# A change to a kernel

A Trainium2 kernel in Tile. Each change is traced through the code before it is run; then its result is given, and at the end why.

## The inputs

From the reference program:

~~~python
D_MODEL = 1024
BATCH = 1
SEQ = 512
DEPTH = 1
CHUNK = 64
Q_BLOCK = 128
MEM_LEN = 256
MIX_WIDTH = D_MODEL
FOX_WIDTH = MIX_WIDTH // 2
FOX_HEAD_DIM = 64
FOX_HEADS = FOX_WIDTH // FOX_HEAD_DIM
GLA_WIDTH = MIX_WIDTH - FOX_WIDTH
GLA_HEADS = 4
GLA_VALUE_DIM = GLA_WIDTH // GLA_HEADS
GLA_KEY_DIM = GLA_VALUE_DIM // 2
GLA_KEY_WIDTH = GLA_HEADS * GLA_KEY_DIM
GLA_GATE_RANK = 16
GLA_TAU = 16.0
XATTN_HEADS = 4
XATTN_HEAD_DIM = D_MODEL // XATTN_HEADS
D_FF = 4 * D_MODEL
EPS = 1e-6
IN_SIZES = (FOX_WIDTH, FOX_WIDTH, FOX_WIDTH, FOX_HEADS,
            GLA_KEY_WIDTH, GLA_KEY_WIDTH, GLA_WIDTH, GLA_GATE_RANK, GLA_WIDTH)
IN_WIDTH = sum(IN_SIZES)
DEPTH_2 = 2
N_A_LAYERS = DEPTH_2 // 2
N_B_LAYERS = DEPTH_2 - N_A_LAYERS
CONV_WIDTH = 31
HEAD_DIM = 64
N_HEADS = D_MODEL // HEAD_DIM
N_KV_HEADS = N_HEADS // 4
GROUP = N_HEADS // N_KV_HEADS
WINDOW = 128
BLOCK = 128
N_BUCKETS = 32
MAX_DISTANCE = 128
D_FF_2 = -(-8 * D_MODEL // (3 * 256)) * 256
NEG_INF = -1e30
def setup_inputs(seed=0):
    out = dict(first_inputs(seed))
    for name, value in second_inputs(seed + 1).items():
        if name != "x":
            out[name + "_2"] = value
    return out
def setup_inputs(seed=0):
    import zlib
    import numpy as np
    out = dict(_drawn_inputs(seed))
    spreads = {}
    factors = {'fox_b_f': 2.769,
     'fox_q_norm_g': 8.0,
     'fox_k_norm_g': 8.0,
     'gla_b_gate': 8.0,
     'gla_out_norm_g': 6.251,
     'norm_xattn_g': 8.0,
     'norm_mem_g': 8.0,
     'xattn_q_norm_g': 8.0,
     'xattn_k_norm_g': 8.0,
     'norm_mlp_g': 3.053,
     'conv_b_pw1_2': 49.09,
     'conv_b_dw_2': 27.128,
     'conv_ln_b_2': 53.76,
     'conv_b_pw2_2': 33.712,
     'norm_kv_2': 28.008,
     'sinks_2': 32.184,
     'norm_ffn_2': 8.0,
     'conv_ln_g_2': 8.0,
     'rel_bias_2': 3.026}
    for name, (base, spread) in spreads.items():
        noise = np.random.default_rng([zlib.crc32(name.encode()), seed]).standard_normal(out[name].shape)
        drawn = base * np.exp(spread * noise) if base else spread * noise
        out[name] = __import__('jax').numpy.asarray(drawn.astype(out[name].dtype))
    for name, factor in factors.items():
        out[name] = (out[name] * factor).astype(out[name].dtype)
    return out
~~~

## The kernel

This version passes the check below. Parts that the changes do not touch are left out, as marked.

~~~python
import math
from contextlib import ExitStack
import numpy as np
import concourse.bass as bass
import concourse.tile as tile
from concourse import bass_utils, mybir
from concourse._compat import with_exitstack
F32 = mybir.dt.float32
F32R = mybir.dt.float32r
BF16 = mybir.dt.bfloat16
I32 = mybir.dt.int32
U8 = mybir.dt.uint8
# ... lines 13 to 17 left out
P = 128
D = 1024
S = 512
NT = D // P
# ... lines 22 to 27 left out
TAPS = 31
PAD = TAPS - 1
FQ, FK, FV, FF, GQ, GK, GV, GLR, GR = 0, 512, 1024, 1536, 1544, 1800, 2056, 2568, 2584
COLS = {}
_n = 0
for _name, _w in [
    ("g_mix", 8), ("g_xat", 8), ("g_mem", 8), ("g_mlp", 8), ("g_mix0", 8), ("g_mix1", 8),
    ("g_ffn0", 8), ("g_ffn1", 8), ("g_kv", 8), ("g_fin", 8), ("b_pw1", 16), ("b_dw", 8),
    ("ln_g", 8), ("ln_b", 8), ("b_pw2", 8), ("b_gate", 2), ("g_gla", 4), ("g_fq", 1),
    ("g_fk", 1), ("g_xq", 2), ("g_xk", 2), ("b_f", 1), ("sinks", 16), ("w_dw", 8 * TAPS),
    ("rel", 16), ("w_g2", 256),
]:
    COLS[_name] = (_n, _w)
    _n += _w
NCOL = _n
PAIRS = [(t, 4 + t) for t in range(4)] + [(8 + t, 12 + t) for t in range(4)]
HPERM = [h for pair in PAIRS for h in pair]
FBLK = [8, 7, 7]
PHASED = [4, 5, 6, 7]
# ... lines 47 to 52 stand in the diff
    ratio = np.log(np.maximum(d, 1).astype(np.float32) / np.float32(max_exact)) / np.float32(
        math.log(128 / max_exact))
    large = max_exact + (ratio.astype(np.float32) * np.float32(16)).astype(np.int32)
    b = np.where(d < max_exact, d, np.minimum(large, 31))
    oh = np.zeros((P, 384), np.float32)
    for dd in range(128):
        oh[b[dd], 255 - dd] = 1.0
    neg = np.full((P, 384), NEG, np.float32)
    neg[:, 128:256] = 0.0
    return oh, neg
def shape_constants():
    ident = np.eye(P, dtype=np.float32)
    ones = np.ones((P, P), np.float32)
    q = np.arange(P)
    causal = np.where(q[None, :] <= q[:, None], 0.0, NEG).astype(np.float32)
    glam = ((q[:, None] // 64 == q[None, :] // 64) & (q[:, None] <= q[None, :])).astype(np.float32)
    reset = np.ones((P, S), np.float32)
    reset[:, ::64] = 0.0
# ... lines 71 to 77 left out
    return np.concatenate([ident, ones, causal, glam, reset, sel, oh, neg], axis=1)
KC = {"ident": (0, 128), "ones": (128, 128), "causal": (256, 128), "glam": (384, 128),
      "reset": (512, 512), "sel": (1024, 8), "oh": (1032, 384), "neg": (1416, 384)}
PHASES = ["mix", "xattn", "mlp", "conv", "ffn0", "band", "ffn1"]
def weight_plan(phases):
    r = lambda a, n: list(range(a, a + n))
    fm = lambda w, cols, r0=0, nk=8: ("fm", w, r0, nk, cols)
    tm = lambda w, c0: [("tm", w, 0, 4, r(c0, 512)), ("tm", w, 512, 4, r(c0, 512))]
    plan = []
    for ph in phases:
        if ph == "mix":
            first = r(FF, 8) + [-1] * 24 + r(GLR, 16) + [-1] * 80
            cols = first + r(GK, 256) + r(GQ, 256) + r(GR, 512) + [-1] * 128
            plan += [fm("w_in", cols[i * 256:(i + 1) * 256]) for i in range(5)]
# ... lines 92 to 96 left out
        elif ph == "xattn":
            plan += [fm("xattn_wq", r(i * 256, 256)) for i in range(4)]
            plan += [fm("xattn_wo", r(i * 256, 256)) for i in range(4)]
        elif ph == "mlp":
# ... lines 101 to 103 left out
        elif ph == "conv":
            plan += [fm("conv_w_pw1_2", r(i * 128, 128) + r(D + i * 128, 128)) for i in range(8)]
            plan += [fm("conv_w_pw2_2", r(i * 256, 256)) for i in range(4)]
        elif ph in ("ffn0", "ffn1"):
            l = int(ph[-1])
            f = 0
            for n in FBLK:
                for j in range(f, f + n):
                    plan.append(fm(("ffn_w_up_2", l), r(j * 128, 128) + r(DFF2 + j * 128, 128)))
                plan += [fm(("ffn_w_down_2", l), r(i * 256, 256), f * P, n) for i in range(4)]
                f += n
        elif ph == "band":
# ... lines 116 to 120 left out
def pack_weights(inp, plan):
# ... lines 122 to 132 left out
    for u, (kind, w, r0, nk, cols) in enumerate(plan):
        a = get(w)
        a = a[qr] if kind == "fmperm" else a[r0:r0 + nk * P]
        c = np.array(cols)
# ... lines 137 to 140 left out
def pack_cols(inp):
# ... lines 142 to 159 left out
    put("b_dw", fmv(A("conv_b_dw_2")))
# ... lines 161 to 177 left out
def matrix_order():
    out = [(t, g, m) for t in PHASED for g in range(4) for m in range(NMAT)]
    return out + [(t, k) for t in sorted(CUT) for k in range(CUT[t][0])]
def pack_matrices(inp):
# ... lines 182 to 184 left out
    for n, key in enumerate(order):
        a = out[n // 16, :, n % 16, :]
        if len(key) == 2:
            i = np.arange(P)
            a[i, i] = w[key[1], key[0] * P:(key[0] + 1) * P]
            continue
# ... lines 191 to 198 left out
def drive(main, filler):
    due = 0.0
    for want in main:
        due += want
        while due > 0:
            step = next(filler, None)
# ... lines 205 to 209 left out
def drain(filler):
    for _ in filler:
        pass
class Builder:
    def __init__(self, ctx, tc, phases, xT, memT, wst, cst, kst, mat, out):
# ... lines 215 to 223 left out
        self.tp = pool("tmp", 10)
# ... lines 225 to 231 left out
    def nm(self, s):
        self.n += 1
        return f"{s}_{self.n}"
    def tmp(self, shape=None, dt=F32, name="t"):
        return self.tp.tile(shape or [P, S], dt, tag="t2k", name=self.nm(name))
    def small(self, shape, dt=F32, name="s"):
        return self.sp.tile(shape, dt, tag="small", name=self.nm(name), bufs=24)
    def bank(self, name="ps"):
        return self.pp.tile([P, S], F32, tag="ps", name=self.nm(name))
    def act_quad(self, name, halves=(0, 1)):
        a = {}
        for h in halves:
            for part in "HL":
                t = self.ap_.tile([P, 4, S], F32R, tag="a8", name=self.nm(name + part))
                a["q" + part, h] = t
                for k in range(4):
                    a[part, 4 * h + k] = t[:, k, :]
        return a
    @staticmethod
    def kt(a, part, k):
        return a[part, k]
    def col(self, name, i=0, n=1):
        o, w = COLS[name]
        return self.cst[:, o + i:o + i + n]
    def usize(self, u):
        kind, w, r0, nk, cols = self.plan[u]
        return nk, len(cols)
# ... lines 259 to 268 left out
    def open_unit(self):
        u = self.u_split
        nk, c = self.usize(u)
        H = self.wp.tile([P, 2048], F32R, tag="wH", name=self.nm("wH"))
        L = self.wp.tile([P, 2048], F32R, tag="wL", name=self.nm("wL"))
        view = lambda t: t[:, :nk * c].rearrange("p (k c) -> p k c", c=c)
        self.spl[u] = (view(H), view(L), nk)
        self.u_split += 1
        return H, L
    def split_cols(self, raw, H, L, s):
        self.nc.scalar.copy(H[:, s], raw[:, s])
        self.nc.vector.tensor_tensor(L[:, s], raw[:, s], H[:, s].bitcast(F32), ALU.subtract)
# ... lines 281 to 283 left out
    def split_high(self):
# ... lines 285 to 291 left out
        raw = self.raw.pop(u)
        H, L = self.open_unit()
        n = nk * c
        self.nc.scalar.copy(H[:, :n], raw[:, :n])
        self.low = lambda: self.nc.vector.tensor_tensor(L[:, :n], raw[:, :n], H[:, :n].bitcast(F32), ALU.subtract)
# ... lines 297 to 299 left out
    def unit(self, ahead=True):
        u = self.u_used
        while self.u_split <= u:
            self.split()
        self.u_used += 1
        while self.u_loaded <= u + 2 and self.u_loaded < len(self.plan):
            self.load()
        if ahead and self.u_split <= u + 1:
            self.split()
        return self.spl.pop(u)
# ... lines 310 to 314 left out
    def fm_steps(self, ps, W, ct, x, ks, first, last, n=S):
        H, L, nk = W
        cs = slice(ct * P, (ct + 1) * P)
        for k in ks:
            self.mm3(ps[:, :n], H[:, k, cs], L[:, k, cs], self.kt(x, "H", k)[:, :n],
                     self.kt(x, "L", k)[:, :n], k == first, k == last)
            yield 0.65
    def fm_gen(self, W, ct, x, done):
        nk = W[2]
        ps = self.bank("mm")
        yield from self.fm_steps(ps, W, ct, x, range(nk), 0, nk - 1)
        done(ps)
    def fm(self, W, ct, x):
        out = []
        drain(self.fm_gen(W, ct, x, out.append))
        return out[0]
    def tm_gen(self, x, nb, evac):
        banks = [self.bank("mm") for _ in range(nb)]
        for half in range(2):
            H, L, nk = self.unit()
# ... lines 335 to 343 left out
    def kouter(self, x, prepare):
        W = []
        ps = [self.bank("mm") for _ in range(4)]
        for k in range(4):
            prepare(k)
            if not W:
                W = [self.unit(), self.unit()] if self.u_used else self.first_units(2)
            for c in range(4):
                drain(self.fm_steps(ps[c], W[c // 2], c % 2, x, [k], 0, 7))
        for k in range(4, 8):
            prepare(k)
        return ps, lambda c: drain(self.fm_steps(ps[c], W[c // 2], c % 2, x, range(4, 8), 0, 7))
    def newton(self, v, n, out=None):
        nc = self.nc
        y = out if out is not None else self.small([P, n])
        i = self.small([P, n], I32)
        t = self.small([P, n])
        nc.vector.tensor_scalar(i, v.bitcast(I32), 1, None, ALU.arith_shift_right)
        nc.vector.tensor_scalar(y.bitcast(I32), i, -1, 0x5F3759DF, ALU.mult, ALU.add)
        for _ in range(3):
            nc.vector.tensor_tensor(t, y, y, ALU.mult)
            nc.vector.scalar_tensor_tensor(t, t, -0.5, v, ALU.mult, ALU.mult)
            nc.vector.scalar_tensor_tensor(y, t, 1.5, y, ALU.add, ALU.mult)
        return y
    def ssq_add(self, tiles_seen, src, n=S, eng=None):
        nc = self.nc
        if tiles_seen == 0:
            self.ssq = self.sp.tile([P, S], F32, tag="ssq", name=self.nm("ssq"), bufs=2)
            nc.scalar.activation(self.ssq[:, :n], src, AF.Square)
        else:
            q = self.tmp(name="sq")
            nc.scalar.activation(q[:, :n], src, AF.Square)
            (eng or nc.gpsimd).tensor_tensor(self.ssq[:, :n], self.ssq[:, :n], q[:, :n], ALU.add)
    def token_sums(self, src, n=S):
        nb = n // P
        ps = self.bank()
        for j in range(nb):
            self.nc.tensor.matmul(ps[:, j:j + 1], lhsT=src[:, j * P:(j + 1) * P], rhs=self.ones[:, 0:1],
                                  start=True, stop=True)
        return ps[:, :nb]
    def rms_col(self, n=S):
        nc = self.nc
        nb = n // P
        s = self.token_sums(self.ssq, n)
        v = self.small([P, nb])
        nc.vector.tensor_scalar(v, s, 1.0 / D, EPS, ALU.mult, ALU.add)
# ... lines 390 to 392 left out
    def diagonal(self, r, nb):
        dg = self.tmp([P, nb, P], name="dg")
# ... lines 395 to 397 left out
    def spread_ps(self, dg, nb):
        ps = self.bank()
        self.nc.tensor.matmul(ps[:, :nb * P], lhsT=self.ones, rhs=dg.rearrange("p a b -> p (a b)"), start=True,
# ... lines 401 to 409 left out
    def split_gain(self, x, k, src, gcol, n=S):
        H, L = self.kt(x, "H", k)[:, :n], self.kt(x, "L", k)[:, :n]
        self.nc.scalar.activation(H, src, AF.Copy, scale=gcol)
        self.nc.vector.scalar_tensor_tensor(L, src, gcol, H.bitcast(F32), ALU.mult, ALU.subtract)
    def split_ap(self, H, L, src):
        self.nc.scalar.copy(H, src)
        self.nc.vector.tensor_tensor(L, src, H.bitcast(F32), ALU.subtract)
    def split_plain(self, x, k, src):
        self.split_ap(x["H", k], x["L", k], src)
    def add_h(self, t, ps, bias=None):
        nc = self.nc
        if bias is None:
            nc.vector.tensor_tensor(self.h[:, t, :], ps, self.h[:, t, :], ALU.add)
        else:
            nc.vector.scalar_tensor_tensor(self.h[:, t, :], ps, bias, self.h[:, t, :], ALU.add, ALU.add)
    def finish_h(self, t):
        if t == 0 and self.gnext:
            self.x = self.act_quad("x")
        if self.gnext:
            self.split_gain(self.x, t, self.h[:, t, :], self.col(self.gnext, t))
            self.ssq_add(t, self.h[:, t, :])
        elif self.phases[-1] == "ffn1":
            self.ssq_add(t, self.h[:, t, :], eng=self.nc.vector)
            self.nc.scalar.activation(self.h[:, t, :], self.h[:, t, :], AF.Copy, scale=self.col("g_fin", t))
    def first_units(self, n):
        us = []
        for u in range(n):
            us.append(self.spl.pop(u))
            self.u_used += 1
        return us
    def build(self):
# ... lines 441 to 443 left out
        cols = COLS["w_g2"][0]
        self.cst = self.cp.tile([P, cols], F32, name="cst")
        self.kst = self.cp.tile([P, 256], F32, name="kst")
        self.h = self.hp.tile([P, NT, S], F32, name="h")
        self.ident = self.kst[:, 0:128]
        self.ones = self.kst[:, 128:256]
# ... lines 450 to 452 left out
        for u in range(2):
            raws.append(self.wp.tile([P, 2048], F32, tag="raw", name=self.nm("raw")))
        self.u_loaded = 2
        for k in range(0, NT, 2):
# ... lines 457 to 463 left out
        nc.scalar.dma_start(out=self.cst[:, o:], in_=self.cst_d[:, o:cols])
# ... lines 465 to 467 left out
        def prepare(k):
            if k in self.prepared:
                return
            self.prepared.add(k)
# ... lines 472 to 500 left out
    def project(self, y, bias=None, early=None):
# ... lines 502 to 512 left out
        def rest(done_ks):
# ... lines 514 to 526 left out
        self.nc.scalar.activation(o, ps, AF.Copy, scale=r)
# ... lines 528 to 553 left out
        nc.scalar.activation(a, a, AF.Exp, scale=-1.0)
# ... lines 555 to 558 left out
    def ph_mix(self, ph):
# ... lines 560 to 607 left out
        pre, rest = self.project(y)
# ... lines 609 to 613 left out
        for _ in range(12):
# ... lines 615 to 620 left out
    def fox(self, qk, fv, sel, chl, idb, cab, y):
# ... lines 622 to 624 left out
        def scores(i):
# ... lines 626 to 628 left out
            rs, cs = slice(j * 64, j * 64 + 64), slice(j * 64, j * 64 + 40)
# ... lines 630 to 666 left out
    def gla_front(self, pool, chl, E):
# ... lines 668 to 676 left out
        W = {}
# ... lines 678 to 708 left out
        for t in range(2):
# ... lines 710 to 713 left out
            bc.append(pool.tile([P, S], F32, name=f"bc{t}"))
# ... lines 715 to 719 left out
        for t in range(2):
# ... lines 721 to 731 left out
            dl = self.tmp([P, 8, 64], name="dl")
            nc.gpsimd.tensor_tensor(dl, bv[:, :, 63:64].to_broadcast([P, 8, 64]), bv, ALU.subtract)
            nc.scalar.activation(dl, dl, AF.Exp, scale=1.0 / 16)
            k2 = dl.rearrange("p c s -> p (c s)")
            nc.vector.tensor_tensor(k2, gk, k2, ALU.mult)
            nc.scalar.activation(dec[:, t, :], bv[:, :, 63], AF.Exp, scale=1.0 / 16)
            k2s.append(k2)
        sg = T([P, 4, S], "sg")
        for t in range(4):
# ... lines 741 to 745 left out
            zz = self.tmp(name="zz")
            nc.vector.tensor_tensor(zz, ps, rb, ALU.mult)
            nc.scalar.activation(sg[:, t, :], zz, AF.Silu)
        gv = self.ap_.tile([P, 4, S], F32, tag="a8", name="gv")
        drain(self.tm_gen(x, 4, lambda b, ps: nc.scalar.activation(gv[:, b, :], ps, AF.Copy, scale=r[:, b:b + 1])))
        E.update(r=r, kd=kd, qd=qd, k2t=k2t, dec=dec, sg=sg, gv=gv)
    def gla_back(self, pool, gm, E):
# ... lines 753 to 758 left out
        def scores(bp, j):
# ... lines 760 to 762 left out
            ps = self.bank().rearrange("p (a t c) -> p a t c", a=2, t=2)
# ... lines 764 to 769 left out
        def state(c):
            b, rs = c // 2, slice((c % 2) * 64, (c % 2) * 64 + 64)
            ps = self.bank()
# ... lines 773 to 775 left out
            for t in range(2):
                for j in range(2):
# ... lines 778 to 781 left out
                    else:
                        nc.vector.scalar_tensor_tensor(sprev[hs, t, c + 1, :], sprev[hs, t, c, :],
                                                       dec[hs, t, c:c + 1], src, ALU.mult, ALU.add)
# ... lines 785 to 790 left out
        for bp in range(2):
            oo = [self.tmp([P, 2, 2, P], name="oo") for _ in range(2)]
            for j in range(2):
                rs = slice(j * 64, j * 64 + 64)
                ps = self.bank().rearrange("p (a t c) -> p a t c", a=2, t=2)
# ... lines 796 to 813 left out
        for h in range(4):
            ps = self.bank()
            for b in range(4):
                nc.tensor.transpose(ps[:, b * P:(b + 1) * P], on[b][:, h * P:(h + 1) * P], self.ident)
            t = self.tmp(name="yt")
            nc.vector.scalar_tensor_tensor(t, ps, self.col("g_gla", h), sg[:, h, :], ALU.mult, ALU.mult)
            self.split_plain(y, 4 + h, t)
            yield 1.0
    def softmax(self, ps, n):
        nc = self.nc
        m, s = self.small([P, 1]), self.small([P, 1])
        nc.vector.reduce_max(m, ps, axis=AX.X, negate=True)
        p = self.tmp(name="p")
# ... lines 827 to 830 left out
    def memory_kv(self):
        nc = self.nc
        keep = self.ssq
        raw = []
        for i in range(4):
            t = self.tmp([P, 2, M], name="mem")
            nc.scalar.dma_start(out=t, in_=self.memT[:, 2 * i:2 * i + 2, :])
            raw.append(t)
        mx = {}
        for part in "HL":
            t = self.ap_.tile([P, 8, M], F32R, tag="a8", name=self.nm("mx"))
            for k in range(8):
                mx[part, k] = t[:, k, :]
        for k in range(8):
            src = raw[k // 2][:, k % 2, :]
            self.split_gain(mx, k, src, self.col("g_mem", k), M)
            self.ssq_add(k, src, M)
        gqk = self.px.tile([P, 2], F32, name="gqk")
        nc.vector.tensor_tensor(gqk, self.col("g_xq", 0, 2), self.col("g_xk", 0, 2), ALU.mult)
# ... lines 850 to 853 left out
        def put(rows):
            def ev(b, ps):
                if rm[0] is None:
                    rm[0] = self.rms_col(M)
                rows.append(self.tm_rows(ps, rm[0][:, b:b + 1]))
            return ev
        rows = [[], []]
        def turn(g):
            for b in range(2):
                ps = self.transposes(rows[g][b])
                for j in range(2):
                    nc.scalar.activation(kx[:, 4 * g + j:4 * g + 4:2, b * P:(b + 1) * P], ps[:, j::2, :], AF.Copy,
                                         scale=gqk[:, j:j + 1])
        for g in range(2):
            yield from self.tm_gen(mx, 2, put(rows[g]))
            self.head_norm(rows[g], 2, 256)
        for g in range(2):
            yield from self.tm_gen(mx, 2, lambda b, ps: nc.scalar.activation(
                vx[:, b, g * S:(g + 1) * S], ps, AF.Copy, scale=rm[0][:, b:b + 1]))
            turn(g)
        self.ssq = keep
    def ph_xat(self, ph):
# ... lines 876 to 880 left out
        with tc.tile_pool(name="p3", bufs=2) as pool:
# ... lines 882 to 884 left out
            def queries(hd):
                W = self.unit()
# ... lines 887 to 889 left out
                for i in range(2):
                    def done(ps):
                        nc.scalar.copy(q[:, i, :], ps)
                        s = self.tmp(name="xsq")
                        nc.scalar.activation(s, ps, AF.Square)
                        sq.append(s)
                    yield from self.fm_gen(W, i, x, done)
# ... lines 897 to 900 left out
                nc.vector.tensor_tensor(sq[0], sq[0], sq[1], ALU.add)
                st[hd] = sq[0]
            def factors(hd):
                sm = self.token_sums(st[hd])
                v = self.small([P, 4])
                nc.vector.tensor_tensor(v, sm, r2, ALU.mult)
                nc.vector.tensor_scalar(v, v, 1.0 / 256, EPS, ALU.mult, ALU.add)
# ... lines 908 to 912 left out
            def scores(hd, bp):
                q, rq = qs[hd], rqs[hd]
                ps = self.bank("xs").rearrange("p (a b) -> p a b", b=M)
# ... lines 916 to 920 left out
                m, s = self.small([P, 2]), self.small([P, 2])
                nc.vector.reduce_max(m, ps, axis=AX.X, negate=True)
                nc.vector.tensor_tensor(m, m, rq[:, 2 * bp:2 * bp + 2], ALU.mult)
                p = self.tmp([P, 2, M], name="xp")
                for j in range(2):
                    b = 2 * bp + j
                    nc.scalar.activation(p[:, j, :], ps[:, j, :], AF.Exp, bias=m[:, j:j + 1],
                                         scale=rq[:, b:b + 1], accum_out=s[:, j:j + 1])
# ... lines 929 to 931 left out
            def turn(hd, bp):
                p = probs.pop((hd, bp))
                ps = self.bank("xt").rearrange("p (k a b) -> p k a b", k=2, a=2)
# ... lines 935 to 937 left out
                pt = self.tmp([P, 2, 2, P], name="xpt")
                (nc.vector.tensor_copy if bp else nc.scalar.copy)(pt, ps)
                pts[hd, bp] = pt.rearrange("p k a b -> p k (a b)")
            def values(hd, bp):
                pt = pts.pop((hd, bp))
                if bp == 0:
                    pos[hd] = [self.bank("xo") for _ in range(2)]
# ... lines 945 to 965 left out
            pre, rest = self.project(y)
# ... lines 967 to 969 left out
            rest(range(6))
    def ph_mlp(self, ph):
# ... lines 972 to 974 left out
        for fb in range(4):
            hid = self.act_quad("hid")
            for u in range(4):
                W = self.unit()
                for i in range(2):
                    ps = self.fm(W, i, x)
                    if rb is None:
                        rb = self.rms_late()
                    t = self.tmp(name="u")
                    nc.vector.scalar_tensor_tensor(t, ps, 0.0, rb, ALU.max, ALU.mult)
                    nc.scalar.activation(t, t, AF.Square)
# ... lines 986 to 989 left out
    def down(self, hid, last):
        for u in range(4):
            W = self.unit()
            for i in range(2):
                t = 2 * u + i
                self.add_h(t, self.fm(W, i, hid))
                if last:
                    self.finish_h(t)
    def ph_ffn(self, ph):
# ... lines 999 to 1001 left out
        for bi, n in enumerate(FBLK):
            hid = self.act_quad("hid")
            for j in range(n):
                W = self.unit()
                pg = self.fm(W, 0, x)
                if rb is None:
                    rb = self.rms_late()
                g = self.tmp(name="g")
                nc.vector.tensor_tensor(g, pg, rb, ALU.mult)
                nc.scalar.activation(g, g, AF.Silu)
                nc.gpsimd.tensor_tensor(g, g, rb, ALU.mult)
                pu = self.fm(W, 1, x)
# ... lines 1014 to 1016 left out
    def ph_con(self, ph):
        nc, tc = self.nc, self.tc
        x = self.x
        with tc.tile_pool(name="pc", bufs=1) as pool:
            ys = [pool.tile([P, S], F32, name=f"cy{t}x") for t in range(NT)]
            wd = lambda t, k: self.col("w_dw", t * TAPS + k)
            glus, side, other, pcs, xs, es, mats = {}, {}, {}, {}, {}, {}, []
            place = {key: n for n, key in enumerate(matrix_order())}
            direct = [t for t in range(NT) if t not in PHASED]
            W_ = 4 * (P + NMAT - 1)
            def load_matrices(n):
                for _ in range(n):
                    if len(mats) < self.mat.shape[0]:
                        m = self.ap_.tile([P, 16, P], F32, tag="a8", name=self.nm("mat"))
                        nc.sync.dma_start(out=m, in_=self.mat[len(mats)])
                        mats.append(m)
# ... lines 1033 to 1045 left out
            def phased(t):
                ps = pcs[t] = self.bank("pc")
                for g in range(4):
                    for m in range(NMAT):
                        nc.tensor.matmul(ps[:, g * P:(g + 1) * P], lhsT=matrix(t, g, m), rhs=xs[t][:, g, m:m + P],
                                         start=m == 0, stop=m == NMAT - 1)
            def from_phases(t):
                e = self.tmp(name="ce")
                nc.scalar.copy(e, pcs.pop(t))
                d = self.dp.tile([P, S], F32, name=f"qh{t}x")
                nc.sync.dma_start(out=d, in_=e)
                eb = es[t] = self.tmp([P, 4, P], name="cf")
                for g in range(4):
                    nc.sync.dma_start(out=eb[32 * g:32 * g + 32],
                                      in_=bass.AP(d.tensor, d.offset + g * P, [[S, 32], [32 * S, 4], [1, P]]))
            def reorder(t):
                nc.scalar.activation(ys[t].rearrange("p (q r) -> p q r", r=4),
                                     es.pop(t).rearrange("p r q -> p q r"), AF.Identity, bias=self.col("b_dw", t))
            def tap(t, k):
                return glus[t][:, 2 + k:2 + k + S]
            def diagonals(t):
                pc = pcs[t] = self.bank("pc")
# ... lines 1068 to 1070 left out
            def products(t):
                acc = []
                ks = range(CUT[t][1], TAPS)
                for n, k in enumerate(ks):
                    pr = pool.tile([P, S], F32, tag="cyb" if n < 2 else "cpr", name=self.nm("cpr"),
                                   bufs=4 if n < 2 else 3)
                    nc.scalar.activation(pr, tap(t, k), AF.Copy, scale=wd(t, k))
                    if n < 2:
                        acc.append(pr)
                    else:
                        nc.gpsimd.tensor_tensor(acc[n % 2], acc[n % 2], pr, ALU.add)
                    if k == ks[-1]:
                        nc.gpsimd.tensor_tensor(acc[0], acc[0], acc[1], ALU.add)
                        side[t] = acc[0]
                    yield
            def chains(t):
                y = ys[t]
                y3 = other[t] = pool.tile([P, S], F32, tag="cyc", name=self.nm("cyc"), bufs=2)
                dst, have = [y, y3], [False, False]
                for n, k in enumerate(range(*CUT[t])):
                    c = n % 2
                    if have[c]:
                        nc.vector.scalar_tensor_tensor(dst[c], tap(t, k), wd(t, k), dst[c], ALU.mult, ALU.add)
                    elif c:
                        nc.vector.tensor_scalar(y3, tap(t, k), wd(t, k), None, ALU.mult)
                    else:
                        nc.vector.tensor_scalar(y, tap(t, k), wd(t, k), self.col("b_dw", t), ALU.mult, ALU.add)
                    have[c] = True
                    yield
            def merge(t):
                y = ys[t]
                nc.vector.tensor_tensor(y, y, other.pop(t), ALU.add)
                if t in pcs:
                    nc.vector.tensor_tensor(y, y, pcs.pop(t), ALU.add)
                nc.vector.tensor_tensor(y, y, side.pop(t), ALU.add)
# ... lines 1106 to 1108 left out
            def fill(steps):
                for which, n in zip(queues, steps):
                    while n > 0 and which["at"] < min(len(ready), merged[0] + 2):
                        if "gen" not in which:
                            which["gen"] = which["make"](ready[which["at"]])
                        if next(which["gen"], which) is which:
# ... lines 1115 to 1121 left out
            def means(t):
                nc.tensor.matmul(mean, lhsT=self.ones, rhs=ys[t], start=not summed, stop=len(summed) == NT - 1)
                summed.append(t)
# ... lines 1125 to 1133 left out
            def phased_last(t):
                for g in range(4):
                    if g % 2 == 0:
                        ps = self.bank("pc")
                    pg = ps[:, g % 2 * P:g % 2 * P + P]
                    for m in range(NMAT):
                        nc.tensor.matmul(pg, lhsT=matrix(t, g, m), rhs=xs[t][:, g, m:m + P],
                                         start=m == 0, stop=m == NMAT - 1)
                    yield
                    gs = slice(32 * g, 32 * g + 32)
                    for r in range(4):
                        rs = slice(32 * r, 32 * r + 32)
                        nc.vector.scalar_tensor_tensor(ys[t][gs, r::4], pg[rs], self.col("b_dw", t)[gs],
                                                       m0[rs, r::4], ALU.add, ALU.subtract)
            def open_gates(u, W):
                ahead = self.u_split <= self.u_used
                if ahead:
                    self.split_high()
                pa, pg = gates.pop(u)
                a, g = self.tmp(name="ca"), self.tmp(name="cg")
# ... lines 1154 to 1159 stand in the diff
                    nc.vector.scalar_tensor_tensor(glu, a, self.col("b_pw1", u), g, ALU.add, ALU.mult)
                    gather(u)
                elif u in PHASED:
                    glu = glus[u] = padded("glu")
                    view = lambda v: v.rearrange("p (q r) -> p r q", r=4)
                    o = glu.rearrange("p (r q) -> p r q", r=4)
                    nc.gpsimd.memset(o[:, :, :NMAT - 1], 0.0)
                    nc.vector.scalar_tensor_tensor(o[:, :, NMAT - 1:], view(a), self.col("b_pw1", u), view(g),
                                                   ALU.add, ALU.mult)
                    to_phases(u)
                else:
                    glu = glus[u] = padded("glu")
                    nc.gpsimd.memset(glu[:, :W_ - S], 0.0)
                    nc.vector.scalar_tensor_tensor(glu[:, W_ - S:], a, self.col("b_pw1", u), g, ALU.add, ALU.mult)
                    ready.append(u)
                fill(FILL["gate"])
                if ahead:
                    self.split_low()
                fill(FILL["rest"])
            def spread(col):
                dg = self.tmp([P, 4, P], name="dg")
                for j in range(4):
                    if j % 2:
                        nc.scalar.activation(dg[:, j, :], self.ident, AF.Copy, scale=col[:, j:j + 1])
                    else:
                        nc.vector.tensor_scalar(dg[:, j, :], self.ident, col[:, j:j + 1], None, ALU.mult)
                return self.spread_ps(dg, 4)
            yy = self.act_quad("yc")
            def front(t):
                y = ys[t]
                nc.vector.tensor_tensor(y, y, R, ALU.mult)
                nc.vector.tensor_tensor(y, y, dR, ALU.subtract)
                nc.scalar.activation(y, y, AF.Silu, bias=self.col("ln_b", t), scale=self.col("ln_g", t))
                nc.scalar.copy(yy["H", t], y)
# ... lines 1194 to 1202 stand in the diff
                            continue
                        if s in ok and s not in done["phased"]:
                            phased(s)
                            done["phased"].append(s)
                        elif s in done["phased"] and s not in done["from"]:
# ... lines 1208 to 1216 stand in the diff
                    if t == 0:
                        rb = self.rms_late()
                    gates[t] = pa, self.fm(W, 1, x)
                    if t == 0:
                        if self.u_split <= self.u_used:
                            self.split()
                        continue
                    if t < 3:
# ... lines 1225 to 1284 stand in the diff
                nc.vector.tensor_tensor(q, s1[:, :4], s1[:, :4], ALU.mult)
                nc.vector.scalar_tensor_tensor(v, s1[:, 4:], EPS, q, ALU.add, ALU.subtract)
                r = self.newton(v, 4)
                R = spread(r)
                nc.vector.tensor_tensor(dr, s1[:, :4], r, ALU.mult)
                dR = spread(dr)
                ps4 = [self.bank("mm") for _ in range(4)]
                for t in range(NT + 1):
                    if t < NT:
                        front(t)
                    if t > 0:
                        back(t - 1)
                        if t <= 4:
                            for c in range(4):
                                drain(self.fm_steps(ps4[c], W[c // 2], c % 2, yy, [t - 1], 0, 7))
            for t in range(NT):
                if t < 4:
                    drain(self.fm_steps(ps4[t], W[t // 2], t % 2, yy, range(4, 8), 0, 7))
                    ps = ps4[t]
                else:
                    if t % 2 == 0:
                        W2 = self.unit()
                    ps = self.fm(W2, t % 2, yy)
                self.add_h(t, ps, self.col("b_pw2", t))
                self.finish_h(t)
    def rel_table(self):
        nc = self.nc
        oh, ng = self.tmp([P, 384], name="oh"), self.tmp([P, 384], name="ng")
        nc.scalar.dma_start(out=oh, in_=self.kst_d[:, KC["oh"][0]:KC["oh"][0] + 384])
        nc.scalar.dma_start(out=ng, in_=self.kst_d[:, KC["neg"][0]:KC["neg"][0] + 384])
        ps = self.bank()
        o = COLS["rel"][0]
        nc.tensor.matmul(ps[:16, :384], lhsT=self.cst[:32, o:o + 16], rhs=oh[:32, :], start=True, stop=True)
        t = self.tmp([P, 384], name="rt")
        nc.vector.tensor_tensor(t[:16, :], ps[:16, :384], ng[:16, :], ALU.add)
# ... lines 1320 to 1322 left out
    def ph_ban(self, ph):
        nc, tc = self.nc, self.tc
        xkv = self.x
        with tc.tile_pool(name="p8", bufs=1) as pool:
# ... lines 1327 to 1330 left out
            W = self.unit()
            ps = [self.fm(W, i, xkv) for i in range(2)]
            for k in range(NT):
                self.split_gain(xq, k, self.h[:, k, :], self.col("g_mix1", k))
            r = self.rms_col()
            nc.scalar.dma_start(out=bias, in_=self.rel_table())
            H, L, _ = self.unit()
            for b in range(4):
                pv = self.bank("mm")
# ... lines 1340 to 1346 left out
                nc.scalar.activation(vv[:, b, :], pv[:, :M], AF.Copy, scale=r[:, b:b + 1])
# ... lines 1348 to 1350 left out
            def queries(u):
                W = self.unit()
                q = pool.tile([P, 2, S], F32, tag="q", name=self.nm("q"), bufs=2)
                qs[u] = q
                for i in range(2):
                    yield from self.fm_gen(W, i, xq, lambda ps: nc.scalar.copy(q[:, i, :], ps))
            drain(queries(0))
            y = {}
            pre, rest = self.project(y)
# ... lines 1360 to 1367 left out
            def main():
                for i in range(n + 3):
# ... lines 1370 to 1383 left out
                    while want > 0:
                        s = next(fill[cur[0]], None)
# ... lines 1386 to 1392 left out
            rest(range(4))
    def band_scores(self, st, item, qs, kk, bias, r8):
# ... lines 1395 to 1403 left out
        ps = self.bank("bs").rearrange("p (a b) -> p a b", b=M)
# ... lines 1405 to 1407 left out
        s = self.tmp([P, 2, M], name="bs")
        nc.vector.scalar_tensor_tensor(s[:, :, k0:], ps[:, :, k0:], r8[:, b:b + 1], bias[:, hs, k0:],
                                       ALU.mult, ALU.add)
        m, e, d = self.small([P, 2]), self.small([P, 2]), self.small([P, 2])
# ... lines 1412 to 1415 left out
        nc.vector.tensor_tensor(e, sink, m, ALU.subtract)
# ... lines 1417 to 1420 left out
        nc.vector.tensor_tensor(d, d, e, ALU.add)
# ... lines 1422 to 1424 left out
    def band_turn(self, st, item):
        nc = self.nc
        u, b, j = item
        s = st["probs"].pop(item)
        kbs = [1] if b == 0 else [0, 1]
        ps = self.bank("bt").rearrange("p (k a b) -> p k a b", k=2, a=2)
# ... lines 1431 to 1433 left out
        pt = self.tmp([P, 2, 2, P], name="bpt")
        (nc.vector.tensor_copy if j else nc.scalar.copy)(pt[:, kbs[0]:], ps[:, kbs[0]:])
        st["pts"][item] = pt.rearrange("p k a b -> p k (a b)")
    def band_values(self, st, item, vv, y):
        nc = self.nc
        u, b, j = item
        pt = st["pts"].pop(item)
# ... lines 1441 to 1443 left out
        if j == 0:
            st["po"][u, b] = self.bank("bo")
# ... lines 1446 to 1460 left out
def pack(inputs, phases):
    f = np.float32
    fmx = lambda a, n: np.ascontiguousarray(np.asarray(a)[0].T.reshape(NT, P, n).transpose(1, 0, 2))
# ... lines 1464 to 1471 left out
def program(arrays, phases):
    import concourse.bacc as bacc
    nc = bacc.Bacc("TRN2", target_bir_lowering=False, num_devices=1)
    args = [nc.dram_tensor(n, a.shape, mybir.dt.from_np(a.dtype), kind="ExternalInput").ap()
            for n, a in arrays.items()]
    args.append(nc.dram_tensor("out_0_dram", (P, NT, S), F32, kind="ExternalOutput").ap())
# ... lines 1478 to 1486 left out
~~~

## The check

Each version is built for the chip and then run in the instruction-level simulator with its race detector on. The run must end, and the outputs must be finite and agree with the reference within bounds. A version can fail by a data race, a semaphore race, a deadlock, NaN or inf, wrong values, a read of memory that it has not written, or a refusal by the build. The simulator fills memory that was never written with NaN and refuses most reads of bytes that still belong to an earlier tile. Tile gives a tile its slot at its first write; tiles of one tag take their slots in the order in which the code first writes them, while other ready work may be reordered; a deadlock over slots is found when the kernel is built.

## Change 1, to the kernel above

~~~diff
--- before.py
+++ after.py
@@ -47,6 +47,7 @@
 CUT = {0: (0, 18), 1: (0, 18), 2: (0, 18), 3: (0, 18)}
 FILL = {"sigmoid": (2, 2), "gate": (2, 2), "rest": (5, 4), "tail": (5, 4)}
 NMAT = 9
+BASE = [0, 1, 2, 4]
 def t5_bucket_onehot():
     max_exact = 16
     d = np.arange(128)
@@ -1154,6 +1155,8 @@
                 nc.vector.tensor_tensor(g, pg, rb, ALU.mult)
                 nc.vector.tensor_tensor(a, pa, rb, ALU.mult)
                 nc.scalar.activation(g, g, AF.Sigmoid, bias=self.col("b_pw1", 8 + u))
+                if u == NT - 1:
+                    nc.scalar.activation(self.small([P, 1]), self.ones[:, 0:1], AF.Silu)
                 fill(FILL["sigmoid"] if u < NT - 1 else (1, 0))
                 if u == NT - 1:
                     glu = glus[u] = self.tmp(name="glu")
@@ -1194,9 +1197,8 @@
             def back(t):
                 nc.vector.tensor_tensor(yy["L", t], ys[t], yy["H", t].bitcast(F32), ALU.subtract)
             last = NT - 1
-            early = [t for t in range(NT) if t < last - 1]
             with tc.manual_schedule():
-                done = {"phased": [], "from": [], "reorder": []}
+                done = {"phased": [], "from": [], "base": []}
                 def phase_steps(ok):
                     for s in PHASED:
                         if s == last:
@@ -1208,9 +1210,9 @@
                             from_phases(s)
                             done["from"].append(s)
                             load_matrices(3)
-                        elif s in done["from"] and s not in done["reorder"]:
+                        elif s in done["from"] and s in BASE and s not in done["base"]:
                             reorder(s)
-                            done["reorder"].append(s)
+                            done["base"].append(s)
                 for t in range(NT):
                     W = self.unit(ahead=False)
                     pa = self.fm(W, 0, x)
@@ -1225,60 +1227,67 @@
                         load_matrices(2)
                     open_gates(t - 1, W)
                     phase_steps(range(t - 1))
-                phase_steps([last - 2])
+                for s in PHASED:
+                    if s < last - 1 and s not in done["phased"]:
+                        phased(s)
+                        done["phased"].append(s)
                 open_gates(last, W)
+                W = [self.unit(ahead=False), self.unit(ahead=False)]
                 load_matrices(9)
+                mean, sums = self.bank("cm"), self.bank("cs")
+                sum0, m0, sdev, ssq = (self.tmp(name="cy") for _ in range(4))
+                add = lambda o, a, b: nc.gpsimd.tensor_tensor(o, a, b, ALU.add)
+                add(sum0, ys[BASE[0]], ys[BASE[1]])
+                for t in BASE[2:]:
+                    add(sum0, sum0, ys[t])
+                nc.tensor.matmul(mean, lhsT=self.ones, rhs=sum0, start=True, stop=True)
+                nc.scalar.activation(m0, mean, AF.Copy, scale=1.0 / (P * len(BASE)))
                 phased(last - 1)
-                W = [self.unit(ahead=False), self.unit(ahead=False)]
-                sum0 = self.tmp(name="cy")
-                n0 = 0
-                def presum(t):
-                    nonlocal n0
-                    if n0 == 1:
-                        nc.gpsimd.tensor_tensor(sum0, ys[first], ys[t], ALU.add)
-                    elif n0 > 1:
-                        nc.gpsimd.tensor_tensor(sum0, sum0, ys[t], ALU.add)
-                    n0 += 1
-                first = direct[0]
+                seen = []
+                def square(t):
+                    q = self.tmp(name="cq")
+                    nc.scalar.activation(q, ys[t], AF.Square)
+                    return q
+                def stats(t):
+                    q = square(t)
+                    seen.append(q)
+                    if len(seen) > 1:
+                        add(ssq, seen[0] if len(seen) == 2 else ssq, q)
                 for s in PHASED:
                     if s < last and s not in done["from"]:
                         from_phases(s)
                         done["from"].append(s)
+                for t in BASE:
+                    nc.gpsimd.tensor_tensor(ys[t], ys[t], m0, ALU.subtract)
                 while merged[0] < len(direct):
                     fill(FILL["rest"])
-                for t in direct:
-                    presum(t)
-                for t in early:
-                    if t in PHASED:
-                        if t not in done["reorder"]:
-                            reorder(t)
-                        presum(t)
+                rest = [t for t in direct if t not in BASE]
+                for t in rest:
+                    nc.vector.tensor_tensor(ys[t], ys[t], m0, ALU.subtract)
+                for t in BASE + rest:
+                    stats(t)
                 outs = phased_last(last)
                 next(outs)
-                mean = self.bank("cm")
-                nc.tensor.matmul(mean, lhsT=self.ones, rhs=sum0, start=True, stop=True)
-                m0 = self.tmp(name="cm")
-                nc.scalar.activation(m0, mean, AF.Copy, scale=1.0 / (P * len(early)))
-                sums = self.bank("cs")
-                cols = [(j, w) for j in range(4) for w in range(2)]
-                def stats(t):
-                    q = self.tmp(name="cq")
-                    nc.scalar.activation(q, ys[t], AF.Square)
-                    for j, w in cols:
-                        nc.tensor.matmul(sums[:, 4 * w + j:4 * w + j + 1], lhsT=(ys[t], q)[w][:, j * P:(j + 1) * P],
-                                         rhs=self.ones[:, 0:1], start=t == 0 and j + w == 0,
-                                         stop=t == last and j + w == 4)
-                for t in range(last):
-                    if t == last - 1:
-                        reorder(t)
-                    nc.vector.tensor_tensor(ys[t], ys[t], m0, ALU.subtract)
-                    if t % 2 == 1:
-                        next(outs, None)
-                    if t >= 2:
-                        stats(t - 2)
+                next(outs)
+                n = 0
+                for t in PHASED[:-1]:
+                    if t in BASE:
+                        continue
+                    view = lambda v: v.rearrange("p (q r) -> p q r", r=4)
+                    nc.vector.scalar_tensor_tensor(view(ys[t]), es.pop(t).rearrange("p r q -> p q r"),
+                                                   self.col("b_dw", t), view(m0), ALU.add, ALU.subtract)
+                    next(outs, None)
+                    stats(t)
+                    rest.append(t)
+                add(sdev, ys[rest[0]], ys[rest[1]])
+                for t in rest[2:]:
+                    add(sdev, sdev, ys[t])
                 drain(outs)
-                for t in range(last - 2, NT):
-                    stats(t)
+                q = square(last)
+                for i, (part, w) in enumerate(((sdev, 0), (ssq, 1), (ys[last], 0), (q, 1))):
+                    for j in range(4):
+                        nc.tensor.matmul(sums[:, 4 * w + j:4 * w + j + 1], lhsT=part[:, j * P:(j + 1) * P],
+                                         rhs=self.ones[:, 0:1], start=i + j == 0, stop=i == 3 and j == 3)
                 v, q, dr = self.small([P, 4]), self.small([P, 4]), self.small([P, 4])
                 s1 = self.small([P, 8])
                 nc.vector.tensor_scalar(s1, sums[:, :8], 1.0 / D, None, ALU.mult)
~~~

### Trace

1. The hunks, in order.
- H1: adds `BASE = [0, 1, 2, 4]`.
- H2: one Silu on ScalarE at `u == NT - 1`, from `self.ones[:, 0:1]` into a new tile of tag "small".
- H3: drops `early`; renames key "reorder" to "base".
- H4: `reorder(s)` in `phase_steps` only for s in BASE.
- H5: rewrites the tail. It touches banks `mean`, `sums`, "pc" (tag "ps"), t2k tiles `sum0, m0, sdev, ssq`, "cq", "ce", "cf", the tiles `ys`, the weight tags wH/wL, and the start flags of the `sums` matmuls.

2. H2. `self.ones` is `kst[:, 128:256]`, already read by earlier matmuls. Shapes are [128,1] in and out, both SBUF. Silu lies between a Sigmoid and later Copy and Square calls. The Trainium skill, "ScalarE: Activation LUTs", states that the back end places a table load before each activation that needs one. The output is never read, so no value depends on it.

3. `phase_steps(range(t - 1))` by hand; s = 7 is skipped.
- t=5, ok 0..3: nothing.
- t=6, ok 0..4: `phased(4)`.
- t=7, ok 0..5: s=4 takes `from_phases(4)`; s=5 takes `phased(5)`.

The branches are `if/elif/elif`, one step per s per call. After the loop: phased = [4,5], from = [4], base = []. The loop lines that call `phase_steps` are all printed, and the call stands once per trip.

4. What did the removed `phase_steps([last - 2])` do? With ok = [5]: s=4 is in from and not in reorder, so `reorder(4)`; s=5 takes `from_phases(5)`. The replacement is `if s < last - 1 and s not in done["phased"]: phased(s)`. Both 4 and 5 are already in phased, so it emits nothing. `reorder(4)` is no longer called here.

5. Is `reorder(4)` called anywhere else? The old fallback `if t not in done["reorder"]: reorder(t)` is removed too. In the new tail the loop `for t in PHASED[:-1]` has `if t in BASE: continue`, which skips 4. No call of `phase_steps` remains after the t loop. So `reorder` is never called, and `es[4]` is never popped.

6. Who writes `ys[4]`? The printed writers are `reorder(t)`, `chains(t)` and `merge(t)` for tiles in `ready` (only the `else` branch appends, so 0..3), `phased_last(7)`, and the new fused instruction for 5 and 6. None names t = 4. Lines 1033–1045 (matrix, padded, to_phases) are left out; they precede the convolution.

7. First access to `ys[4]`: `for t in BASE[2:]: add(sum0, sum0, ys[t])` runs t = 2, then t = 4. This GpSimd instruction reads tile "cy4x" before any write under that name. Since a tile receives its slot at its first write, the read has no written bytes behind it. The later `tensor_tensor(ys[4], ys[4], m0, subtract)` is the first write, and it reads the same unwritten tile. Two endings are open. Pool "pc" is opened after pools such as "p3" have closed, so its bytes may still belong to an earlier tile, and the simulator refuses such a read. Otherwise the bytes were never written at all, and the read fails as one of memory that the version has not written. If neither caught it, whatever those bytes hold would pass through `sum0`, `mean` and `m0` into every `ys`.

8. Are `ys[0..2]` merged when `sum0` reads them? The drain `while merged[0] < len(direct)` now comes after the sum. Steps available, reading the FILL pairs as per-queue budgets: `ready` gains 0 in the open_gates call at t=1. Each call gives 2+2+5 = 9 and 2+2+4 = 8 steps. `chains` has 18 taps per tile and `products` 13. Calls u=0..6 give about 7+6×9 = 61 and 6+6×8 = 54 steps, and u=7 adds 8 and 6. Three tiles need 54 and 39 steps, four need 72 and 52. Tiles 0..2 fit the budget and tile 3 does not, which matches BASE leaving out 3. The order of the queues and the merge call (lines 1106–1108 and 1115–1121) are left out, so this is not proven.

9. Slots of tag "t2k", 10 bufs. `es[4]` has DMA writers and no reader, so it is released after its writes. Live in the tail: `glu` 7 until gathered, `sum0`, `m0`, then ce/cf for 5 and 6. At the first `stats` calls: `m0`, `es[5]`, `es[6]`, two "cq" tiles and `ssq`, six in all. `sdev` is first written later; at the end `sdev`, `ssq`, `m0` and `q` are live. The count stays below 10.

10. PSUM banks. In the tail `pcs[5]` stays until `from_phases(5)`, which now follows `phased(6)`. Live together: `pcs[5]`, `mean`, `pcs[6]`, and the gates of 7 until their VectorE reads, five at most. `phased_last` takes two banks, then `sums`. The pool size is left out; the Trainium skill, "PSUM — Partial Sum Buffer", gives 8 banks per partition.

11. Flags on `sums`. `start=i + j == 0` sets first_mm once. By the same page this clears the bits of the bank on all four quadrants written.
- i=0: columns 0..3; column 0 is overwritten with start, 1..3 find clear bits and are overwritten.
- i=1: columns 4..7 are overwritten likewise.
- i=2 adds `ys[7]` onto 0..3, and i=3 adds `q` onto 4..7.

The accumulation is sound.

12. Arithmetic of the statistics. `m0` is the sum over 4×128 channels times `1/(P*len(BASE))`, the exact mean of the BASE tiles. Their deviations therefore sum to zero per token, and leaving them out of `sdev` is valid. `rest` is [3,5,6], giving `sdev`; `ys[7]` joins by matmul. `ssq`: stats on 0,1,2,4,3,5,6, with the second call adding `seen[0] + q`; tile 7 joins by matmul. All eight are covered, provided `ys[4]` held data.

13. The fused reorder for 5 and 6. Output `view(ys[t])` is [P,128,4], `es` as "p q r" is [P,128,4], `view(m0)` matches. It computes (e + b_dw) − m0, all operands from partition 0 in SBUF. The generator yields four times: two direct `next` calls, two in the loop, then `drain` emits g=3's evacuation. `m0` is written before all of these.

14. Engines and weights. GpSimd operands are SBUF only; `mean` is read by ScalarE. The two `self.unit(ahead=False)` calls moved ahead of `phased(6)` but still follow the last matmuls of unit 7, so the old slots can be released.

15. Weighing. Steps 3 to 7 show a fault that holds on every schedule: `reorder(4)` is never emitted, and `add(sum0, sum0, ys[4])` reads a tile that nothing wrote. Slots, banks and flags close; step 8 stays unproven but would give only wrong values at the end. The forecast is a failure at that read of unwritten memory, with NaN as the lesser reading of the same fault.

Verdict before the run: it reads memory that it has not written, or goes out of bounds (chance of passing: 5 in 100).

### Result

The version read memory that it had not written, or went out of bounds.

~~~text
RuntimeError: Attempt to read data for sbuf tensor cy4x_5642 (id: 647) accessed memory that's potentially conflicting with
  - fv_119 (line 577, id: 21)
  - chl_120 (line 578, id: 22)
~~~

## Trying a fix

Steps 4 to 7 found this fault. The message's cy4x_5642 is `ys[4]`, read before any write by `add(sum0, sum0, ys[t])` at t = 4. The listed fv_119 and chl_120 are earlier tiles whose bytes it overlaps. The repair must emit `reorder(4)` before that sum.

~~~diff
--- before.py
+++ after.py
@@ -1232,4 +1232,8 @@
                         phased(s)
                         done["phased"].append(s)
+                for s in BASE:
+                    if s in done["from"] and s not in done["base"]:
+                        reorder(s)
+                        done["base"].append(s)
                 open_gates(last, W)
                 W = [self.unit(ahead=False), self.unit(ahead=False)]
~~~

After the t loop, 4 is in "from" and not in "base", so `reorder(4)` fills all of `ys[4]` before `sum0` reads it. It stands where the passing version had it, so `es[4]` frees its t2k slot early and needs none anew. Tiles 5 and 6 keep the fused form. The remaining risk is a fault in the new tail that the refusal hid: tiles 0 to 2 unmerged at the sum, or a slot cycle. The counts make both unlikely. Chance of passing: 86 in 100.

The patched version passed the check.

The run confirms that emitting `reorder(4)` before the sum clears the refusal, and it shows no second fault; the patched version was not run on a chip. The patch cures the fault: `ys[4]` now gets its data. It gives up no part of the change, since tiles 5 and 6 keep the fused form. By the order of the code, the loop would also write `ys[4]` in time just before `add(sum0, ys[BASE[0]], ys[BASE[1]])`. No run tested any hunk alone.

## Why change 1 failed

By the check, most reads of bytes that still belong to an earlier tile are refused, that of a GpSimd `add` among them, so a tile read that way must be written before its first read. In the passing kernel `phase_steps([last - 2])` gave s = 4 its third stage, with `if t not in done["reorder"]: reorder(t)` as a fallback. Change 1 removed both, while it kept 4 in `BASE` and so out of the fused write.

A chip would be harmed too (not run): by the code, stale bytes would replace one 128-channel tile and enter `m0` and `ssq`.

The trace in hindsight. The forecast was right, and steps 3 to 7 decided it. Step 6's list of writers is incomplete: it omits the in-place subtraction of `m0` over `BASE` and `front(t)`, which do write `ys[4]`, but only after reading it, so its conclusion stands. The result settles step 7's open endings: the build accepted the kernel and the simulator refused the read. Steps 6, 8 and 10 rested on left-out lines. The patched version keeps the early sum of `ys[0..2]`, the slots, the banks and the `sums` flags, so the doubt of step 8 did not lead to a failure of the check.

To carry over. When a change removes a call to a stage-per-call stepper such as `phase_steps`, or filters its branches by a new set, count the calls each item still receives. Then confirm that its last stage, the one writing the tile, is emitted before the first read.
